# A change to a kernel

A Trainium2 kernel in raw Bass. Each change is traced through the code before it is run; then its result is given, and at the end why.

## The inputs

From the reference program:

~~~python
D_MODEL = 1024
BATCH = 1
SEQ = 1024
DEPTH = 1
N_MIXERS = 4
EPS = 1e-6
SB_HEADS = 16
SB_HEAD_DIM = D_MODEL // SB_HEADS
SB_WIDTH = SB_HEADS * SB_HEAD_DIM
SB_BLOCK = 128
HG_HEAD_DIM = 128
HG_WIDTH = D_MODEL
HG_HEADS = HG_WIDTH // HG_HEAD_DIM
HG_CHUNK = 64
M2_WIDTH = 2 * D_MODEL
M2_HEAD_DIM = 64
M2_HEADS = M2_WIDTH // M2_HEAD_DIM
M2_GROUPS = 8
M2_STATE = 128
M2_CONV = 4
M2_CHUNK = 128
M2_CONV_DIM = M2_WIDTH + 2 * M2_GROUPS * M2_STATE
M2_IN = M2_WIDTH + M2_CONV_DIM + M2_HEADS
RET_HEADS = 4
RET_QK_DIM = D_MODEL // RET_HEADS
RET_V_WIDTH = 2 * D_MODEL
RET_V_DIM = RET_V_WIDTH // RET_HEADS
RET_CHUNK = 128
RET_ROT_BASE = 10000.0
RET_IN = 2 * D_MODEL + 2 * RET_V_WIDTH
kernel_name = "hybrid_interleaved_sb_hgrn2_ssd_retention"
F32 = jnp.float32
_drawn_inputs = setup_inputs
def setup_inputs(seed: int = 0) -> dict:
    key = jax.random.key(seed)
    ks = jax.random.split(key, 24)
    nA, nB, nC, nD = (_layers_of(m) for m in range(N_MIXERS))
    def w(k, shape, fan_in):
        return jax.random.normal(k, shape, F32) * (fan_in ** -0.5)
    def gain(k, shape):
        return 1.0 + 0.02 * jax.random.normal(k, shape, F32)
    dt0 = jnp.exp(jax.random.uniform(ks[12], (nC, M2_HEADS), F32, math.log(1e-3), math.log(1e-1)))
    return {
        "x": jax.random.normal(ks[0], (BATCH, SEQ, D_MODEL), F32),
        "norm_g": gain(ks[1], (DEPTH, D_MODEL)),
        "sb_w_in": w(ks[2], (nA, D_MODEL, 4 * SB_WIDTH), D_MODEL),
        "sb_w_out": w(ks[3], (nA, SB_WIDTH, D_MODEL), SB_WIDTH),
        "hg_w_in": w(ks[4], (nB, D_MODEL, 4 * HG_WIDTH), D_MODEL),
        "hg_lb_logits": 0.5 * jax.random.normal(ks[5], (DEPTH, HG_WIDTH), F32),
        "hg_norm_g": gain(ks[6], (nB, HG_WIDTH)),
        "hg_w_out": w(ks[7], (nB, HG_WIDTH, D_MODEL), HG_WIDTH),
        "m2_w_in": w(ks[8], (nC, D_MODEL, M2_IN), D_MODEL),
        "m2_conv_w": w(ks[9], (nC, M2_CONV, M2_CONV_DIM), M2_CONV),
        "m2_conv_b": 0.02 * jax.random.normal(ks[10], (nC, M2_CONV_DIM), F32),
        "m2_dt_bias": dt0 + jnp.log(-jnp.expm1(-dt0)),
        "m2_a_log": jnp.log(jax.random.uniform(ks[13], (nC, M2_HEADS), F32, 1.0, 16.0)),
        "m2_d": gain(ks[14], (nC, M2_HEADS)),
        "m2_norm_g": gain(ks[15], (nC, M2_WIDTH)),
        "m2_w_out": w(ks[16], (nC, M2_WIDTH, D_MODEL), M2_WIDTH),
        "ret_w_in": w(ks[17], (nD, D_MODEL, RET_IN), D_MODEL),
        "ret_w_out": w(ks[18], (nD, RET_V_WIDTH, D_MODEL), RET_V_WIDTH),
        "final_g": gain(ks[19], (D_MODEL,)),
    }
def setup_inputs(seed=0):
    import zlib
    import numpy as np
    out = dict(_drawn_inputs(seed))
    spreads = {}
    factors = {'norm_g': 4.656, 'final_g': 2.838}
    for name, (base, spread) in spreads.items():
        noise = np.random.default_rng([zlib.crc32(name.encode()), seed]).standard_normal(out[name].shape)
        drawn = base * np.exp(spread * noise) if base else spread * noise
        out[name] = __import__('jax').numpy.asarray(drawn.astype(out[name].dtype))
    for name, factor in factors.items():
        out[name] = (out[name] * factor).astype(out[name].dtype)
    return out
~~~

## The kernel

This version passes the check below. Parts that the changes do not touch are left out, as marked.

~~~python
from contextlib import ExitStack
import concourse.bass as bass
from concourse import mybir
ALU = mybir.AluOpType
ACT = mybir.ActivationFunctionType
F32 = mybir.dt.float32
F32R = mybir.dt.float32r
U8 = mybir.dt.uint8
P = 128
D = 1024
S = 1024
HEADS = 16
HD = D // HEADS
PAIRS = HEADS // 2
KB = D // P
HALF = 512
GQ = HALF // P
SLOTS = 16
EPS = 1e-6
SCALE = HD ** -0.5
UNITS0 = 3
T_PER_PAIR, AV_PER_PAIR = 26, 24
# ... lines 23 to 36 left out
STEADY, LAST = plan(True), plan(False)
FIRST_SKIPS = 8
def t_base(p):
    if isinstance(p, int) and p == PAIRS:
        return t_base(PAIRS - 1) + T_PER_PAIR - 2
    return T_PER_PAIR * p + (2 - FIRST_SKIPS)
def av_base(p):
    return AV_PER_PAIR * p - FIRST_SKIPS
def is_last(p):
    return isinstance(p, int) and p == PAIRS - 1
def is_tail(p):
    return isinstance(p, int) and p == PAIRS
def is_first(p):
    return isinstance(p, int) and p == 0
def wait(eng, sem, value):
    if not isinstance(value, int) or value > 0:
        eng.wait_ge(sem, value)
def units_at(p, s):
    if isinstance(p, int) and (p == 0 and s < 4 or p == PAIRS and s >= 4):
        return []
    return (LAST if isinstance(p, int) and p >= PAIRS - 1 else STEADY)[s][1]
def av_at(p, s):
    if s > 0:
        return units_at(p, s - 1)
    return [] if is_first(p) else [(-1, -1, 1, 0, GQ - 1)]
def v_t_at(p, s):
    return None if isinstance(p, int) and p >= PAIRS - 1 else STEADY[s][0]
def proj_slots(p):
    return range(SLOTS // 2) if is_last(p) else range(SLOTS)
def proj_part(p, s):
    if is_last(p):
        return s // 4, 2 * (s % 4), 2 * (s % 4) + 1
    return (s % 4) // 2, 4 * (s % 2), 4 * (s % 2) + 3
def kind_of(p, s):
    return "g" if is_last(p) else "kvqg"[s // 4]
def evac_at(p, s):
    if s % 2 or is_tail(p) or (is_first(p) and s == 0):
        return None
    number = 2 * UNITS0 + 8 * p + s // 2 - 1
    if s == 0:
        return "g", 1, number
    if is_last(p):
        return ("g", s // 4 - 1, 2 * UNITS0 + 8 * p + s // 4 - 1) if s in (4, 8) else None
    return kind_of(p, s - 1), ((s - 1) % 4) // 2, number
def gate_at(p, s):
    evac = evac_at(p, s)
    if not evac or evac[0] != "g":
        return None
    return evac[1], 2 * p - 1 if s == 0 else 2 * p + evac[1]
PROLOGUE = (("k", 0), ("v", 0), ("k", 1), ("v", 1), ("q", 0), ("q", 1))
X_ACT = [(3, 0), (3, 1), (6, 0), (7, 0), (6, 1), (7, 1)]
X_DVE = [(0, 0), (1, 0), (2, 0), (0, 1), (1, 1), (2, 1), (4, 0), (5, 0), (4, 1), (5, 1)]
X_SCALED = {piece: (of, at + 1) for of, pieces in enumerate((X_DVE, X_ACT)) for at, piece in enumerate(pieces)}
XT_BEHIND = 3
WARM_UP = 34
BANKS = 5
LAST_TILE = 2 * KB - 1
PIECES = (slice(0, HALF // 2), slice(HALF // 2, HALF))
ACT_COLS = 344
def pieces_of(n):
    return PIECES if n == LAST_TILE else (slice(0, HALF),)
PARTIAL_TILES = 3
ORDER = [*range(PARTIAL_TILES, KB), *range(PARTIAL_TILES), *range(KB, 2 * KB)]
EARLY = [(n, b) for n in [*range(PARTIAL_TILES), *ORDER[:BANKS]] for b in range(PAIRS - 1)]
EARLY_BY_SLOT = {(PAIRS - 1, s): n for s, n in zip(range(8, 16), (7, 3, 2, 2, 4, 3, 4, 3))}
EARLY_BY_SLOT |= {(PAIRS, s): 4 for s in range(5)}
X_COUNT = [sum(ORDER[m] >= PARTIAL_TILES for m in range(at % 4, at + 1, 4)) for at in range(2 * KB)]
PARTIAL_SLOTS = (8, 11, 13)
WO_RING = 4
WO_BY_SLOT = {1: (0,), 2: (1,), 3: (2,), 4: (3,), 5: (4,), 6: (5,), 7: (6,), 9: (7,)}
LATE_LO = 8
WO_TAIL = {1: (8, 9), 2: (10,), 3: (11,), 4: (12, 13)}
WO_AFTER = (14, 15)
LATE_GATES = {1: 0, 10: 4, 11: 8}
def z_offset(i):
    return 2 * P if P * (i + 1) == HALF + P else 0
def stick_breaking_layer(nc, x, norm_g, w_in, w_out, final_g, out):
    o_hi_dram = nc.dram_tensor("o_hi_scratch", [PAIRS, P, S], F32).ap()
    o_lo_dram = nc.dram_tensor("o_lo_scratch", [PAIRS, P, S], F32).ap()
    with ExitStack() as ctx:
        def sb(name, shape, dt=F32):
            return ctx.enter_context(nc.sbuf_tensor(name, shape, dt))
        def ps(name, shape, dt=F32):
            return ctx.enter_context(nc.psum_tensor(name, shape, dt))
        def sem(name):
            return ctx.enter_context(nc.semaphore(name))
        hT = sb("hT", [P, 2, KB, S], F32R)
        arena = sb("arena", [P, 2, 4, 2 * S], F32R)
        w_raw = sb("w_raw", [P, 2, HALF])
        a_g = [sb("a_group0", [P, GQ, HALF]), sb("a_group1", [P, GQ, S])]
        aT = sb("aT", [P, 2, 2, HALF], F32R)
        aT_pad = sb("aT_pad", [P, 2, 2 * P], F32R)
# ... lines 129 to 139 left out
        newton = sb("newton", [P, KB])
        eps_col = sb("eps_col", [P, 1])
        with nc.sbuf_tensor("w_split", [P, 2, 2, KB, P], F32R) as w_split:
# ... lines 143 to 147 left out
        def x_piece(b, part):
            return x_blocks[b][:, part * HALF:(part + 1) * HALF]
        def q_of(par, hh):
            return arena[:, par, 0, hh * S:(hh + 1) * S]
        def k_of(par, hh, swapped):
            return arena[:, par, 2 if swapped else 1, hh * S:(hh + 1) * S]
        def v_of(par):
            return arena[:, par, 3, :].rearrange("p (b x d) -> p b x d", b=KB, x=4)
        def w_out_of(half, hl):
            return arena[:, half, 2 * hl:2 * hl + 2, :].rearrange("p a (b n) -> p (a b) n", n=HALF)
# ... lines 158 to 181 left out
        qk_hi = sem("qk_hi")
        qk_split = sem("qk_split")
# ... lines 184 to 217 left out
        out_ready = sem("out_ready")
        out_ready_act = sem("out_ready_act")
        last_rough = sem("last_rough")
        stored = [sem(f"stored{b}") for b in range(2)]
# ... lines 222 to 224 left out
        def wait_wo(eng, n):
            eng.wait_ge(wo_loaded[n % WO_RING], 16 * (n // WO_RING + 1))
            eng.wait_ge(z_ready, SLOTS * (PAIRS - 1 + n // KB))
        def wait_values(eng, n):
            if n % KB >= KB // 2:
                eng.wait_ge(av_done, AV_PER_PAIR * (PAIRS - 1 + n // KB))
        def wo_lo_part(engine, n):
            engine.tensor_tensor(w_out_of(n // KB, 1)[:, n % KB, :], wo_raw[:, n % WO_RING, :],
                                 w_out_of(n // KB, 0)[:, n % KB, :].bitcast(F32), ALU.subtract
                                 ).then_inc(wo_ready, 1)
        def home_of(n):
            return w_raw[:, n, :] if n < 2 else stage[:, n - 2, :]
        def squares_of(n, piece):
            column = n if piece == 0 else KB
            return ssq[:, column:column + 1]
        y_half = a_g[1][:, :, :].rearrange("p a (b n) -> p (a b) n", b=2)
        def y_of(n):
            return y_half[:, n, :] if n < KB else gate[:, (n % 2) * HALF:(n % 2 + 1) * HALF]
        def out_of(b):
            return [stage[:, 0, :], stage[:, 1, :]] if b % 2 else [oT[:, 0:HALF], oT[:, HALF:S]]
        last_out = stage[:, :, :].rearrange("p a n -> p (a n)")
        def split_of(p, half):
            if is_tail(p):
                cols = slice(half * HALF, (half + 1) * HALF)
                return hT[:, 0, PAIRS - 1, cols], hT[:, 1, PAIRS - 1, cols]
            return o_split[:, 0, :], o_split[:, 1, :]
        def load_x_block(eng, b):
            eng.dma_start(x_blocks[b], x[b * P:(b + 1) * P, :]).then_inc(x_loaded[b], 16)
        def over_pairs(eng, slot, last_slot=6):
            for s in range(SLOTS):
                slot(0, 0, s)
            with eng.Fori(0, (PAIRS - 2) // 2) as two:
                for odd in range(2):
                    for s in range(SLOTS):
                        slot(two * 2 + (1 + odd), 1 - odd, s)
            for s in range(SLOTS):
                slot(PAIRS - 1, 1, s)
            for s in range(last_slot + 1):
                slot(PAIRS, 0, s)
        @block.sync
        def _(sp):
            wo_v = w_out.rearrange("(b p) n -> b p n", p=P)
            def load_w(n, half, buf, columns):
                wait(sp, w_ready, n - 1)
                sp.dma_start(w_raw[:, buf, :], w_in[bass.ds(columns, 1), half, :, :]
                             .rearrange("a p n -> (a p) n")).then_inc(w_loaded[buf], 16)
            def swap_k(p, par):
                sp.wait_ge(qk_split, 4 * p + 2)
                wait(sp, z_ready, SLOTS * p - SLOTS)
                for hh in range(2):
                    for to in range(2):
                        sp.dma_start(k_of(par, hh, True)[HD * to:HD * to + HD, :].bitcast(F32),
                                     k_of(par, hh, False)[HD * (1 - to):HD * (1 - to) + HD, :].bitcast(F32)
                                     ).then_inc(k_swapped, 16)
# ... lines 279 to 289 left out
            def slot(p, par, s):
                if s % 4 < 2 and not (isinstance(p, int) and p >= PAIRS - 1):
                    m = s // 4
                    columns = p + (2 * KB + 1, 1, 3 * KB, KB + 2)[m]
                    load_w(2 * (UNITS0 + 1 + m) + 8 * p + s % 4, s % 4, s % 4, columns)
                if s in (3, 7) and not is_first(p) and not is_tail(p):
                    half = s // 4
                    sp.wait_ge(o_lo, 2 * p - 1 + half)
                    for dram, hl in ((o_hi_dram, 0), (o_lo_dram, 1)):
                        sp.dma_start(dram[bass.ds(p - 1, 1), :, half * HALF:(half + 1) * HALF]
                                     .rearrange("a p n -> (a p) n"),
                                     o_split[:, hl, :].bitcast(F32)).then_inc(o_stored, 16)
                if s == 5 and not (isinstance(p, int) and p >= PAIRS - 1):
                    swap_k(p + 1, 1 - par)
# ... lines 304 to 316 left out
            def load_wo(n):
                if n == 0:
                    sp.wait_ge(proj_done, 2 * UNITS0 + 8 * (PAIRS - 1))
                wait(sp, wo_ready, n - WO_RING + 1)
                sp.dma_start(wo_raw[:, n % WO_RING, :], wo_v[n % KB, :, (n // KB) * HALF:(n // KB + 1) * HALF]
                             ).then_inc(wo_loaded[n % WO_RING], 16)
            def load_o(half, b):
                cols = slice(half * HALF, (half + 1) * HALF)
                for dram, hl in ((o_hi_dram, 0), (o_lo_dram, 1)):
                    sp.dma_start(hT[:, hl, b, cols].bitcast(F32), dram[b, :, cols]).then_inc(o_loaded[half][b], 16)
            def load_xs(n):
                if n < 2:
                    sp.wait_ge(w_ready, 2 * UNITS0 + 2 + 8 * (PAIRS - 1))
                else:
                    sp.wait_ge(gate_ready, 2 * PAIRS - 3 + n)
                sp.dma_start(home_of(n), x[n * P:(n + 1) * P, 0:HALF]).then_inc(xs_loaded[n], 16)
            for n in range(WO_RING + 1):
                load_wo(n)
            slot(PAIRS - 1, 1, 3)
            load_wo(5)
            sp.wait_ge(proj_done, 2 * UNITS0 + 8 * (PAIRS - 1) + 1)
            sp.wait_ge(o_stored, 64 * (PAIRS - 2))
            for b in range(3):
                load_o(0, b)
            load_wo(6)
            for b in range(3, PAIRS - 2):
                load_o(0, b)
            sp.wait_ge(o_stored, 64 * (PAIRS - 2) + 32)
            load_o(0, PAIRS - 2)
            load_xs(0)
            load_wo(7)
            load_xs(1)
            slot(PAIRS - 1, 1, 7)
            sp.wait_ge(proj_done, 2 * UNITS0 + 8 * (PAIRS - 1) + 2)
            sp.wait_ge(o_stored, 64 * (PAIRS - 1))
            for b in range(PAIRS - 1):
                load_o(1, b)
                if b == 3:
                    load_xs(2)
            def load_x(n):
                wait(sp, y_sum, n - 3)
                if n == 0:
                    sp.wait_ge(t_done, t_base(PAIRS))
                if ORDER[n] < PARTIAL_TILES:
                    return
                b, nh = ORDER[n] % KB, ORDER[n] // KB
                sp.dma_start(a_g[0][:, n % 4, :], x[b * P:(b + 1) * P, nh * HALF:(nh + 1) * HALF]
                             ).then_inc(xr_loaded[n % 4], 16)
            for n in range(KB, KB + WO_RING):
                load_wo(n)
            sp.wait_ge(a_ready, SLOTS * PAIRS)
            sp.dma_start(rest[:, 1, 0:S], final_g.rearrange("(a n) -> a n", a=1).to_broadcast([P, S])
                         ).then_inc(fg_loaded, 16)
            for n in range(4):
                load_x(n)
            for n in range(KB + WO_RING, 2 * KB):
                load_wo(n)
            for n in range(4, 2 * KB):
                load_x(n)
            sp.wait_ge(out_ready, KB)
            sp.dma_start(out[S - P:S, ACT_COLS:S], last_out[:, ACT_COLS:S]).then_inc(stored[(KB - 1) % 2], 16)
        @block.tensor
        def _(pe):
            def project_pass(ring, bank, half, b, n):
                wl, hl = ((0, 0), (0, 1), (1, 0))[n]
                return nc.tensor.matmul(bank[:, :], w_split[:, ring, wl, b, :],
                                        hT[:, hl, b, half * HALF:(half + 1) * HALF],
                                        start=(b == 0 and n == 0), stop=(b == KB - 1 and n == 2))
            def project(ring, bank, half, b):
                for n in range(3):
                    mm = project_pass(ring, bank, half, b, n)
                return mm
            def transpose_v(t_index, t_bank, half_index, buf):
                pe.wait_ge(stage_ready, half_index + 1)
                wait(pe, t_lo, t_index - 1)
                for b in range(GQ):
                    last = nc.tensor.transpose(t_ps[t_bank][:, b * P:(b + 1) * P],
                                               stage[:, buf, b * P:(b + 1) * P], ident[:, :])
                last.then_inc(t_done, 1)
            def transpose_x(n):
                half, b = n // KB, n % KB
                wait(pe, xt_lo, n - 3)
                for i in range(4):
                    scaled, count = X_SCALED[4 * half + i, b // GQ]
                    pe.wait_ge((x_scaled, x_scaled_act)[scaled], count)
                    last = nc.tensor.transpose(z_banks[n % 4][:, i * P:(i + 1) * P],
                                               x_blocks[4 * half + i][:, b * P:(b + 1) * P], ident[:, :])
                last.then_inc(xt_done, 1)
# ... lines 405 to 410 left out
            def project_first():
                for part in range(2):
                    pe.wait_ge(w_hi, part + 1)
                    for b in range(GQ * part, GQ * part + GQ):
                        pe.wait_ge(xt_hi, b + 1)
                        project_pass(0, proj_ps, 0, b, 0)
                        if b % GQ:
                            pe.wait_ge(xt_lo, b)
                            project_pass(0, proj_ps, 0, b - 1, 1)
                            if part == 0:
                                transpose_x(b + 3)
                    pe.wait_ge(xt_lo, GQ * part + GQ)
                    project_pass(0, proj_ps, 0, GQ * part + GQ - 1, 1)
                    if part == 0:
# ... lines 425 to 429 left out
            for h, (kind, half) in enumerate(PROLOGUE):
# ... lines 431 to 447 left out
                if h == 1:
                    pe.wait_ge(w_ready, 2 * unit + 2)
                    for b in range(GQ, KB):
                        mm = project_pass(unit % 2, o_ps, half, b, 2)
                mm.then_inc(proj_done, 1)
                if h in (2, 4):
                    transpose_v(h // 2 - 1, h // 2 - 1, h - 1, 1)
            early = list(EARLY)
            def project_out(n, b, piece=0):
                nh, tokens = n // KB, slice((n % KB) * P, (n % KB + 1) * P)
                at = ORDER.index(n) + piece
                cols = pieces_of(n)[piece]
                partial = n < PARTIAL_TILES and b < PAIRS - 1
                last = PAIRS - 2 if partial else KB - 1
                first = PAIRS - 1 if n < PARTIAL_TILES and not partial else 0
                if n == 0 and partial or n == ORDER[0] and b == KB - 1 or n == KB:
                    pe.wait_ge(wo_ready, n // KB * KB + b + 1)
                if n in (0, GQ) and b < PAIRS - 1:
                    pe.wait_ge(o_loaded[n // GQ][b], 32)
                if n == ORDER[0] and b == PAIRS - 1:
                    pe.wait_ge(o_lo, 2 * PAIRS)
                if b == first:
                    if n == 0 and partial:
                        pe.wait_ge(stage_ready, 2 * UNITS0 + 8 * (PAIRS - 1) + 2)
                    elif partial or at == 0:
                        pe.wait_ge(partial_sum, n)
                    elif at < BANKS:
                        pe.wait_ge(beta_ready, SLOTS * PAIRS)
                    else:
                        pe.wait_ge(y_sum, at - BANKS + 1)
                bank = proj_ps if partial else y_banks[at % BANKS]
                for m, (ol, wl) in enumerate(((0, 0), (0, 1), (1, 0))):
                    mm = nc.tensor.matmul(bank[:, cols], hT[:, ol, b, tokens], w_out_of(nh, wl)[:, b, cols],
                                          start=(b == first and m == 0), stop=(b == last and m == 2))
                if partial and b == last:
                    mm.then_inc(partial_done, 1)
                return mm
            def scores(p, par, s):
                hh, i = s // 8, s % 8
                width = P * (i + 1)
                if s == 0:
                    pe.wait_ge(qk_split, 4 * p + 4)
                    pe.wait_ge(k_swapped, 64 * p + 64)
                    if is_first(p):
                        pe.wait_ge(xt_lo, 2 * KB)
                wait(pe, beta_ready, SLOTS * p + s - 1)
                z, q, first = z_ps[s % 2], q_of(par, hh)[:, i * P:(i + 1) * P], z_offset(i)
                for c in range(0, first + width, HALF):
                    c0, c1 = max(c, first), min(c + HALF, first + max(width, 2 * P))
                    for swapped in (False, True):
                        mm = nc.tensor.matmul(z[:, c0:c1], q, k_of(par, hh, swapped)[:, c0 - first:c1 - first],
                                              start=not swapped, stop=swapped)
                mm.then_inc(z_ready, 1)
            def project_part(p, s):
                half, b0, b1 = proj_part(p, s)
                unit = 0 if is_last(p) else s // 4
                if half == 0:
                    pe.wait_ge(w_ready, 2 * UNITS0 + 8 * p + 2 * unit + b0 // 4 + 1)
                if b0 == 0:
                    pe.wait_ge(stage_ready, 2 * UNITS0 + 8 * p + 2 * unit + half - (is_first(p) and s == 0))
                for b in range(b0, b1 + 1):
                    mm = project((UNITS0 + unit) % 2, proj_ps, half, b)
                if b1 == KB - 1:
                    mm.then_inc(proj_done, 1)
            def slot(p, par, s):
                q_late = is_first(p) and s == 0
                if q_late:
                    project_part(p, s)
                if not is_tail(p):
                    for block in {0: (s, s + 1), 1: ()}.get(s % 8, (s,)):
                        scores(p, par, block)
                if v_t_at(p, s) is not None:
                    t = v_t_at(p, s)
                    transpose_v(t_base(p) + t, t % 2, 2 * UNITS0 + 8 * p + 2 + (s == 8), int(s == 8))
                if not is_tail(p) and s in proj_slots(p) and not q_late:
                    project_part(p, s)
                if isinstance(p, int):
                    for _ in range(EARLY_BY_SLOT.get((p, s), 0)):
                        project_out(*early.pop(0))
                for t, av, ahh, grp, j in av_at(p, s):
                    apar = 1 - par if s < 5 else par
                    pe.wait_ge(t_lo, t_base(p) + t + 1)
                    if j == 0:
                        group = {1: -1, 5: 0, 9: 1, 13: 2}[s]
                        wait(pe, o_summed, 4 * p + group)
                    rel = max(0, j - GQ * grp)
                    for hl in range(2):
                        if rel == GQ - 1:
                            c, moving = HALF - 2 * P, aT_pad[:, hl, :]
                        else:
                            c = rel * P
                            moving = aT[:, av % 2, hl, c:HALF]
                        mm = nc.tensor.matmul(o_ps[:, c:HALF], v_of(apar)[:, j, 2 * ahh:2 * ahh + 2, :]
                                              .rearrange("p x d -> p (x d)"), moving,
                                              start=(j == 0 and hl == 0),
                                              stop=(j == GQ * (grp + 1) - 1 and hl == 1))
                    mm.then_inc(av_done, 1)
                for t, av, thh, grp, j in units_at(p, s):
                    wait(pe, t_lo, t_base(p) + t - 1)
                    if j == 0:
                        pe.wait_ge(a_ready, SLOTS * p + (0 if s < 4 else 4 * (s // 4)))
                    for i2 in range(max(0, j - GQ * grp), GQ):
                        last = nc.tensor.transpose(t_ps[t % 2][:, i2 * P:(i2 + 1) * P],
                                                   a_g[grp][:, i2, j * P:(j + 1) * P], ident[:, :])
                    last.then_inc(t_done, 1)
# ... lines 553 to 555 left out
            for n in ORDER:
                for piece in range(len(pieces_of(n))):
                    for b in range(PAIRS - 1 if n in [*ORDER[:BANKS], *range(PARTIAL_TILES)] else 0, KB):
                        mm = project_out(n, b, piece)
                    mm.then_inc(y_done, 1)
        @block.scalar
        def _(act):
# ... lines 563 to 567 left out
            def root(cols, ready, count):
                act.wait_ge(ready, count)
                nc.scalar.activation(rstd[:, cols], ssq[:, cols], ACT.Abs_reciprocal_sqrt, scale=1.0 / D,
                                     bias=eps_col[:, :]).then_inc(root_ready, 1)
            nc.scalar.activation(newton[:, 0:1], eps_col[:, :], ACT.Abs_reciprocal_sqrt).then_inc(table_loaded, 1)
            def square_x(n, b):
                act.wait_ge(x_loaded[b], 16)
                wait(act, x_squared, n)
                nc.scalar.activation(oT[:, :], x_blocks[b], ACT.Square,
                                     accum_out=ssq[:, b:b + 1]).then_inc(x_squared, 1)
            def hi_x(n):
                half, b = n // KB, n % KB
                act.wait_ge(xt_done, n + 1)
                nc.scalar.activation(hT[:, 0, b, half * HALF:(half + 1) * HALF], z_banks[n % 4][:, :],
                                     ACT.Copy, scale=g_col[:, b:b + 1]).then_inc(xt_hi, 1)
            square_x(0, 0)
            square_x(1, 2)
            act.wait_ge(x_squared_dve, 2)
            root(slice(0, 4), x_squared, 2)
            def scale_x(pieces):
                for b, part in pieces:
                    nc.scalar.activation(x_piece(b, part), x_piece(b, part), ACT.Copy, scale=rstd[:, b:b + 1]
                                         ).then_inc(x_scaled_act, 1)
# ... lines 591 to 597 left out
            act.wait_ge(x_squared_dve, 3)
            root(slice(4, 8), x_squared, 5)
            act.wait_ge(rstd_ready, 6)
            scale_x(X_ACT[2:])
            def v_hi(par, half, t_index, t_bank):
                act.wait_ge(t_done, t_index + 1)
                nc.scalar.activation(v_of(par)[:, GQ * half:GQ * half + GQ, 0:4:3, :],
                                     t_ps[t_bank][:, :].rearrange("p (b x d) -> p b x d", b=GQ, x=2),
                                     ACT.Copy).then_inc(t_hi, 1)
            def to_stage(bank, h, buf):
                act.wait_ge(proj_done, h + 1)
                nc.scalar.activation(stage[:, buf, :], bank[:, :], ACT.Copy).then_inc(stage_ready, 1)
            for h, (kind, half) in enumerate(PROLOGUE):
                if h in (2, 4):
                    act.wait_ge(qk_split, h // 2)
                if h in (3, 5):
                    act.wait_ge(t_done, h // 2)
                to_stage((proj_ps, o_ps)[h % 2], h, h % 2)
                if h == 0:
                    for n in range(KB, 2 * KB):
                        hi_x(n)
                if h in (3, 5):
                    v_hi(0, h // 2 - 1, h // 2 - 1, h // 2 - 1)
            def heads_hi(kind, par, half):
                cols = slice(half * HALF, (half + 1) * HALF)
                for hh in range(2):
                    rows = slice(HD * hh, HD * hh + HD)
                    to = q_of(par, hh) if kind == "q" else k_of(par, hh, False)
                    last = nc.scalar.activation(to[rows, cols], stage[rows, half, :], ACT.Copy)
                last.then_inc(qk_hi, 1)
            def split_hi_w(ring, part, unit):
                act.wait_ge(proj_done, 2 * unit - 2)
                act.wait_ge(w_loaded[part], 16 * unit + 16)
                nc.scalar.activation(w_split[:, ring, 0, 4 * part:4 * part + 4, :],
                                     w_raw[:, part, :].rearrange("p (b n) -> p b n", b=4), ACT.Copy
                                     ).then_inc(w_hi, 1)
            act.wait_ge(w_hi, 2 * UNITS0 + 2)
            def slot(p, par, s):
                evac = evac_at(p, s)
                if evac:
                    kind, half, h = evac
                    if kind == "g" and (s == 0 or not is_last(p)):
                        act.wait_ge(qk_split, 4 * p + (4 if s == 0 else 7 + half))
                    elif kind == "v":
                        act.wait_ge(qk_split, 4 * p + 5 + half)
                    elif kind == "q":
                        act.wait_ge(t_done, t_base(p) + STEADY[8 if half else 6][0] + 1)
                    elif is_first(p):
                        act.wait_ge(qk_split, 3 + half)
                    else:
                        act.wait_ge(gate_ready, 2 * p - 1 + half)
                    to_stage(proj_ps, h, half)
                    if kind in "kq":
                        act.wait_ge(stage_ready, h + 1)
                        heads_hi(kind, 1 - par, half)
                if gate_at(p, s):
                    half, number = gate_at(p, s)
                    act.wait_ge(stage_ready, evac[2] + 1)
                    wait(act, o_gated, number - 1)
                    nc.scalar.activation(gate[:, half * HALF:(half + 1) * HALF], stage[:, half, :],
                                         ACT.Sigmoid).then_inc(gate_sig, 1)
                if s % 4 == 1 and av_at(p, s - 1) and (not is_tail(p) or s < 9):
                    _, av, ohh, grp, _ = av_at(p, s - 1)[-1]
                    act.wait_ge(av_done, av_base(p) + av + 1)
                    if ohh == 0:
                        wait(act, o_lo, 2 * p - 1 + grp)
                    rows = slice(HD * ohh, HD * ohh + HD)
                    other = slice(HD - HD * ohh, 2 * HD - HD * ohh)
                    nc.scalar.activation(oT[rows, grp * HALF:(grp + 1) * HALF], o_ps[other, :],
                                         ACT.Copy).then_inc(o_shift, 1)
                for t, av, _, grp, j in (units_at(p, s - 1) if s else av_at(p, 0)):
                    rel = max(0, j - GQ * grp)
                    act.wait_ge(t_done, t_base(p) + t + 1)
                    wait(act, av_done, av_base(p) + av - 1)
                    to = aT_pad[:, 0, P:2 * P] if rel == GQ - 1 else aT[:, av % 2, 0, rel * P:HALF]
                    nc.scalar.activation(to, t_ps[t % 2][:, rel * P:HALF], ACT.Copy).then_inc(t_hi, 1)
                if s in (2, 6) and not is_first(p):
                    half = s // 4
                    act.wait_ge(o_gated, 2 * p - 1 + half)
                    if not is_tail(p):
                        wait(act, o_stored, 64 * (p - 1) + 32 * half)
                    nc.scalar.activation(split_of(p, half)[0], oT[:, half * HALF:(half + 1) * HALF],
                                         ACT.Copy).then_inc(o_hi, 1)
                if is_tail(p):
                    return
                hh, i = s // 8, s % 8
                width, grp, first = P * (i + 1), i // GQ, z_offset(i)
                act.wait_ge(z_ready, SLOTS * p + s + 1)
                wait(act, a_ready, SLOTS * p + s - 1)
# ... lines 687 to 690 left out
                if v_t_at(p, s) is not None:
                    t = v_t_at(p, s)
                    v_hi(1 - par, s // 8, t_base(p) + t, t % 2)
                if s % 4 in (1, 2) and not is_last(p):
                    split_hi_w((UNITS0 + 1 + s // 4) % 2, s % 4 - 1, UNITS0 + 4 * p + s // 4 + 1)
                if is_last(p):
# ... lines 697 to 700 left out
            over_pairs(act, slot)
            for at, n in enumerate(ORDER):
                for piece, cols in enumerate(pieces_of(n)):
                    act.wait_ge(y_sum, at + piece + 1)
                    wait(act, y_squared, at + piece)
                    nc.scalar.activation(rest[:, 0, cols], y_of(n)[:, cols], ACT.Square,
                                         accum_out=squares_of(n, piece)).then_inc(y_squared, 1)
                if n >= KB:
                    b = n - KB
                    act.wait_ge(y_squared, at + piece + 1)
                    act.wait_ge(base_ready, b + 1 + piece)
                    nc.scalar.activation(rstd[:, b:b + 1], squares_of(n, piece), ACT.Abs_reciprocal_sqrt, scale=1.0 / D,
                                         bias=mean_sq[:, b:b + 1]).then_inc(root_ready, 1)
                    act.wait_ge(y_weighted, 2 * b + 1)
                    if b < KB - 1:
                        act.wait_ge(rstd_ready, 3 * (b + 3))
                        nc.scalar.activation(out_of(b)[0], out_of(b)[0], ACT.Copy, scale=rstd[:, b:b + 1]
                                             ).then_inc(out_ready_act, 1)
                        act.wait_ge(out_ready_act, b + 1)
                        act.dma_start(out[b * P:(b + 1) * P, 0:HALF], out_of(b)[0]).then_inc(stored[b % 2], 16)
                        act.wait_ge(out_ready, b + 1)
                        act.dma_start(out[b * P:(b + 1) * P, HALF:S], out_of(b)[1]).then_inc(stored[b % 2], 16)
                        continue
                    act.wait_ge(root_ready, 2 + KB)
                    nc.scalar.activation(last_out[:, 0:ACT_COLS], last_out[:, 0:ACT_COLS], ACT.Copy,
                                         scale=rstd[:, b:b + 1]).then_inc(last_rough, 1)
                    act.wait_ge(last_rough, 1)
                    act.wait_ge(rstd_ready, 3 * (b + 2) + 2)
                    nc.scalar.activation(last_out[:, 0:ACT_COLS], last_out[:, 0:ACT_COLS], ACT.Copy,
                                         scale=newton[:, b:b + 1]).then_inc(out_ready_act, 1)
                    act.wait_ge(out_ready_act, KB)
                    act.dma_start(out[S - P:S, 0:ACT_COLS], last_out[:, 0:ACT_COLS]).then_inc(stored[b % 2], 16)
            for odd in range(2):
                act.wait_ge(stored[odd], 16 * KB)
        @block.vector
        def _(dve):
            def split_hi_w(ring, part):
                nc.vector.tensor_copy(w_split[:, ring, 0, 4 * part:4 * part + 4, :],
                                      w_raw[:, part, :].rearrange("p (b n) -> p b n", b=4)).then_inc(w_hi, 1)
            def rsqrt(cols, n):
                r, m, t = rstd[:, cols], mean_sq[:, cols], newton[:, cols]
                nc.vector.tensor_scalar(m, ssq[:, cols], 1.0 / D, EPS, ALU.mult, ALU.add).then_inc(mean_ready, 1)
                dve.wait_ge(root_ready, n + 1)
                dve.wait_ge(mean_ready, n + 1)
                nc.vector.tensor_tensor(t, r, r, ALU.mult).then_inc(rstd_ready, 1)
                dve.wait_ge(rstd_ready, 3 * n + 1)
                nc.vector.scalar_tensor_tensor(t, t, -0.5, m, ALU.mult, ALU.mult).then_inc(rstd_ready, 1)
                dve.wait_ge(rstd_ready, 3 * n + 2)
                nc.vector.scalar_tensor_tensor(r, t, 1.5, r, ALU.add, ALU.mult).then_inc(rstd_ready, 1)
                dve.wait_ge(rstd_ready, 3 * n + 3)
            nc.vector.memset(aT_pad[:, :, 0:P].bitcast(F32), 0.0)
            nc.vector.memset(eps_col[:, :], EPS)
            nc.vector.memset(rest[:, :, S:S + 1], 0.0).then_inc(consts_ready, 1)
            def square_x(n, b):
                dve.wait_ge(x_loaded[b], 16)
                wait(dve, x_squared_dve, n)
                nc.vector.tensor_tensor_reduce(gate[:, :], x_blocks[b], x_blocks[b], 1.0, 0.0, ALU.mult, ALU.add,
                                               ssq[:, b:b + 1]).then_inc(x_squared_dve, 1)
            def scale_x(pieces):
                for b, part in pieces:
                    nc.vector.tensor_scalar(x_piece(b, part), x_piece(b, part), rstd[:, b:b + 1], None,
                                            ALU.mult).then_inc(x_scaled, 1)
            def lo_x(n):
                half, b = n // KB, n % KB
                cols = slice(half * HALF, (half + 1) * HALF)
                dve.wait_ge(xt_hi, n + 1)
                nc.vector.scalar_tensor_tensor(hT[:, 1, b, cols], z_banks[n % 4][:, :], g_col[:, b:b + 1],
                                               hT[:, 0, b, cols].bitcast(F32), ALU.mult, ALU.subtract
                                               ).then_inc(xt_lo, 1)
            def next_w(n):
                dve.wait_ge(w_loaded[n % 2], 16 * (n // 2 + 1))
                split_hi_w((n // 2) % 2, n % 2)
# ... lines 773 to 794 left out
            def heads_hi(kind, par, half, h, buf):
                dve.wait_ge(stage_ready, h + 1)
                cols = slice(half * HALF, (half + 1) * HALF)
                for hh in range(2):
                    rows = slice(HD * hh, HD * hh + HD)
                    to = q_of(par, hh) if kind == "q" else k_of(par, hh, False)
                    last = nc.vector.tensor_copy(to[rows, cols], stage[rows, buf, :])
                last.then_inc(qk_hi, 1)
            def heads_lo(kind, par, half, buf, count):
                dve.wait_ge(qk_hi, count)
                cols = slice(half * HALF, (half + 1) * HALF)
                for hh in range(2):
                    rows = slice(HD * hh, HD * hh + HD)
                    other = slice(HD - HD * hh, 2 * HD - HD * hh)
                    to = q_of(par, hh) if kind == "q" else k_of(par, hh, False)
                    last = nc.vector.tensor_tensor(to[other, cols], stage[rows, buf, :],
                                                   to[rows, cols].bitcast(F32), ALU.subtract)
                last.then_inc(qk_split, 1)
            def v_lo(par, half, t_index, t_bank):
                dve.wait_ge(t_hi, t_index + 1)
                blocks = slice(GQ * half, GQ * half + GQ)
                nc.vector.tensor_tensor(v_of(par)[:, blocks, 1:3, :],
                                        t_ps[t_bank][:, :].rearrange("p (b x d) -> p b x d", b=GQ, x=2),
                                        v_of(par)[:, blocks, 0:4:3, :].bitcast(F32), ALU.subtract
                                        ).then_inc(t_lo, 1)
# ... lines 820 to 834 left out
            def wo_hi_part(n):
                wait_wo(dve, n)
                nc.vector.tensor_copy(w_out_of(n // KB, 0)[:, n % KB, :], wo_raw[:, n % WO_RING, :]).then_inc(wo_hi, 1)
            def gate_product(half, number):
                dve.wait_ge(gate_sig, number + 1)
                cols = slice(half * HALF, (half + 1) * HALF)
                nc.vector.tensor_tensor(gate[:, cols], stage[:, half, :], gate[:, cols], ALU.mult
                                        ).then_inc(gate_ready, 1)
            def out_lo(p, half):
                dve.wait_ge(o_hi, 2 * p - 1 + half)
                hi, lo = split_of(p, half)
                nc.vector.tensor_tensor(lo, oT[:, half * HALF:(half + 1) * HALF], hi.bitcast(F32),
                                        ALU.subtract).then_inc(o_lo, 1)
# ... lines 848 to 865 left out
            def slot(p, par, s):
                if is_last(p):
                    heads_out(p, s)
                evac = evac_at(p, s)
                if evac:
                    kind, half, h = evac
                    if kind in "kq":
                        heads_lo(kind, 1 - par, half, half, 4 * p + 5 + half + (2 if kind == "q" else 0))
                if gate_at(p, s) and not is_last(p):
                    gate_product(*gate_at(p, s))
                if not is_last(p):
                    heads_out(p, s)
                if s in (2, 6) and not is_first(p) and not (is_last(p) and s == 6):
                    out_lo(p, s // 4)
                if is_tail(p):
                    for n in WO_TAIL.get(s, ()):
                        wo_hi_part(n)
                    return
                width = P * (s % 8 + 1)
                span = rest[:, s % 2, S - 1:(S - 1 - width if width < S else None):-1]
                if is_first(p) and s == 0:
                    dve.wait_ge(restart_ready, 1)
                dve.wait_ge(rest_ready, SLOTS * p + s + 1)
                nc.vector.tensor_tensor_scan(span, span, restart[:, S - 1:(S - 1 - width if width < S else None):-1],
                                             0.0, ALU.mult, ALU.max).then_inc(scan_done, 1)
                if v_t_at(p, s) is not None:
                    t = v_t_at(p, s)
                    v_lo(1 - par, s // 8, t_base(p) + t, t % 2)
                if is_last(p) and s == LATE_LO:
                    out_lo(p, 1)
                if is_last(p) and s in LATE_GATES:
                    gate_product(*gate_at(p, LATE_GATES[s]))
                if is_last(p):
                    for n in WO_BY_SLOT.get(s, ()):
                        dve.wait_ge(wo_hi, n + 1)
                        wait_values(dve, n)
                        wo_lo_part(nc.vector, n)
                if is_last(p) and s in PARTIAL_SLOTS:
                    n = PARTIAL_SLOTS.index(s)
                    dve.wait_ge(partial_done, n + 1)
                    dve.wait_ge(xs_loaded[n], 16)
                    nc.vector.tensor_tensor(home_of(n), proj_ps[:, :], home_of(n), ALU.add
                                            ).then_inc(partial_sum, 1)
            over_pairs(dve, slot)
            def weigh(b, half, cols=slice(0, HALF), whole=True):
                mm = nc.vector.tensor_tensor(out_of(b)[half][:, cols], y_of(b + KB * half)[:, cols],
                                             rest[:, 1, half * HALF + cols.start:half * HALF + cols.stop], ALU.mult)
                if whole:
                    mm.then_inc(y_weighted, 1)
            for at, n in enumerate(ORDER):
# ... lines 916 to 918 left out
                if n >= KB:
                    if b == 0:
                        dve.wait_ge(fg_loaded, 16)
                    wait(dve, stored[b % 2], 32 * (b // 2))
                    dve.wait_ge(y_sum, at)
                    weigh(b, 0)
                    dve.wait_ge(y_squared, ORDER.index(b) + 1)
                    nc.vector.tensor_scalar(mean_sq[:, b:b + 1], ssq[:, b:b + 1], 1.0 / D, EPS, ALU.mult, ALU.add
                                            ).then_inc(base_ready, 1)
                if n < PARTIAL_TILES:
# ... lines 929 to 932 left out
                if n >= KB:
                    wait(dve, y_squared, n - 1)
                for piece, cols in enumerate(pieces_of(n)):
                    dve.wait_ge(y_done, at + piece + 1)
                    nc.vector.tensor_tensor(y_of(n)[:, cols], y_banks[(at + piece) % BANKS][:, cols],
                                            addend[:, cols], ALU.add).then_inc(y_sum, 1)
                    if n < KB:
                        continue
                    dve.wait_ge(y_sum, at + piece + 1)
                    weigh(b, 1, cols, piece + 1 == len(pieces_of(n)))
                    if n == LAST_TILE and piece == 0:
                        dve.wait_ge(y_squared, at + 1)
                        dve.wait_ge(base_ready, b + 1)
                        nc.vector.scalar_tensor_tensor(mean_sq[:, b:b + 1], squares_of(n, 0), 1.0 / D,
                                                       mean_sq[:, b:b + 1], ALU.mult, ALU.add
                                                       ).then_inc(base_ready, 1)
                if n < KB:
                    continue
                r, t, total = rstd[:, b:b + 1], newton[:, b:b + 1], ssq[:, b:b + 1]
                dve.wait_ge(y_squared, at + piece + 1)
                dve.wait_ge(base_ready, b + 1 + piece)
                nc.vector.scalar_tensor_tensor(total, squares_of(n, piece), 1.0 / D, mean_sq[:, b:b + 1],
                                               ALU.mult, ALU.add).then_inc(total_ready, 1)
                done = 3 * (b + 2)
                dve.wait_ge(root_ready, 2 + b + 1)
                dve.wait_ge(total_ready, b + 1)
                nc.vector.scalar_tensor_tensor(t, r, r, total, ALU.mult, ALU.mult).then_inc(rstd_ready, 1)
                dve.wait_ge(rstd_ready, done + 1)
                nc.vector.tensor_scalar(t, t, -0.5, 1.5, ALU.mult, ALU.add).then_inc(rstd_ready, 1)
                dve.wait_ge(rstd_ready, done + 2)
                dve.wait_ge(y_weighted, 2 * b + 2)
                if n == LAST_TILE:
                    nc.vector.tensor_scalar(last_out[:, ACT_COLS:S], last_out[:, ACT_COLS:S], r, t,
                                            ALU.mult, ALU.mult).then_inc(out_ready, 1)
                    continue
                nc.vector.tensor_tensor(r, r, t, ALU.mult).then_inc(rstd_ready, 1)
                dve.wait_ge(rstd_ready, done + 3)
                nc.vector.tensor_scalar(out_of(b)[1], out_of(b)[1], r, None, ALU.mult).then_inc(out_ready, 1)
        @block.gpsimd
        def _(pool):
            pool.dma_start(g_col[:, :], norm_g).then_inc(g_loaded, 16)
            nc.gpsimd.memset(ident[:, :], 0.0).then_inc(zeros_ready, 1)
            pool.wait_ge(zeros_ready, 1)
            nc.gpsimd.affine_select(out=ident[:, :], in_=ident[:, :], compare_op=ALU.not_equal, fill=1.0, base=0,
                                    pattern=[[-1, P]], channel_multiplier=1).then_inc(consts_ready, 1)
            nc.gpsimd.memset(restart[:, 0:S - P], 0)
            pool.wait_ge(consts_ready, 2)
            nc.gpsimd.tensor_copy(restart[:, S - P:S], ident[:, :]).then_inc(restart_ready, 1)
            def lo_w(n, ring, part):
                pool.wait_ge(w_hi, n + 1)
                to = w_split[:, ring, :, 4 * part:4 * part + 4, :]
                nc.gpsimd.tensor_tensor(to[:, 1], w_raw[:, part, :].rearrange("p (b n) -> p b n", b=4),
                                        to[:, 0].bitcast(F32), ALU.subtract).then_inc(w_ready, 1)
            for n in range(2 * UNITS0 + 2):
                if n == 0:
                    pool.wait_ge(x_scaled, 6)
                lo_w(n, (n // 2) % 2, n % 2)
            def wo_lo_late(n):
                pool.wait_ge(wo_hi, n + 1)
                wait_values(pool, n)
                wo_lo_part(nc.gpsimd, n)
            def slot(p, par, s):
                if s in (1, 5) and not is_first(p):
                    half = s // 4
                    pool.wait_ge(o_summed, 4 * p - 1 + half)
                    pool.wait_ge(gate_ready, 2 * p - 1 + half)
                    cols = slice(half * HALF, (half + 1) * HALF)
                    nc.gpsimd.tensor_tensor(oT[:, cols], oT[:, cols], gate[:, cols], ALU.mult
                                            ).then_inc(o_gated, 1)
                if is_tail(p):
                    for n in WO_TAIL.get(s, ()):
                        if n < KB + KB // 2:
                            wo_lo_late(n)
                    return
                i = s % 8
                width = P * (i + 1)
                a = a_g[i // GQ][:, i % GQ, 0:width]
                if is_first(p) and s == 0:
                    pool.wait_ge(consts_ready, 2)
                pool.wait_ge(beta_ready, SLOTS * p + s + 1)
                pool.wait_ge(scan_done, SLOTS * p + s + 1)
                nc.gpsimd.tensor_tensor(a, a, rest[:, s % 2, S + 1 - width:S + 1], ALU.mult
                                        ).then_inc(a_ready, 1)
                if s % 2 and not is_last(p):
                    part = s % 4 // 2
                    lo_w(2 * (UNITS0 + 4 * p + s // 4 + 1) + part, (UNITS0 + 1 + s // 4) % 2, part)
            over_pairs(pool, slot)
            for n in range(KB + KB // 2, 2 * KB):
                wo_lo_late(n)
def kernel(**inputs):
# ... lines 1023 to 1035 left out
    aps = {name: nc.dram_tensor(name, a.shape, F32, kind="ExternalInput").ap() for name, a in arrays.items()}
    out = nc.dram_tensor("out", [S, D], F32, kind="ExternalOutput").ap()
# ... lines 1038 to 1041 left out
~~~

## The check

Each version is built for the chip and then run in the instruction-level simulator with its race detector on. The run must end, and the outputs must be finite and agree with the reference within bounds. A version can fail by a data race, a semaphore race, a deadlock, NaN or inf, wrong values, a read of memory that it has not written, or a refusal by the build. The simulator fills memory that was never written with NaN and refuses most reads of bytes that still belong to an earlier tile.

## Change 1, to the kernel above

~~~diff
--- before.py
+++ after.py
@@ -93,6 +93,7 @@
 LAST_TILE = 2 * KB - 1
 PIECES = (slice(0, HALF // 2), slice(HALF // 2, HALF))
 ACT_COLS = 344
+LAST_PIECES = (slice(ACT_COLS, 684), slice(684, S))
 def pieces_of(n):
     return PIECES if n == LAST_TILE else (slice(0, HALF),)
 PARTIAL_TILES = 3
@@ -373,8 +374,9 @@
                 load_wo(n)
             for n in range(4, 2 * KB):
                 load_x(n)
-            sp.wait_ge(out_ready, KB)
-            sp.dma_start(out[S - P:S, ACT_COLS:S], last_out[:, ACT_COLS:S]).then_inc(stored[(KB - 1) % 2], 16)
+            for piece, cols in enumerate(LAST_PIECES):
+                sp.wait_ge(out_ready, KB + piece)
+                sp.dma_start(out[S - P:S, cols], last_out[:, cols]).then_inc(stored[(KB - 1) % 2], 16)
         @block.tensor
         def _(pe):
             def project_pass(ring, bank, half, b, n):
@@ -486,10 +488,12 @@
                 hh, i = s // 8, s % 8
                 width = P * (i + 1)
                 if s == 0:
-                    pe.wait_ge(qk_split, 4 * p + 4)
+                    pe.wait_ge(qk_split, 4 * p + (3 if is_first(p) else 4))
                     pe.wait_ge(k_swapped, 64 * p + 64)
                     if is_first(p):
                         pe.wait_ge(xt_lo, 2 * KB)
+                if is_first(p) and s == GQ:
+                    pe.wait_ge(qk_split, 4)
                 wait(pe, beta_ready, SLOTS * p + s - 1)
                 z, q, first = z_ps[s % 2], q_of(par, hh)[:, i * P:(i + 1) * P], z_offset(i)
                 for c in range(0, first + width, HALF):
@@ -510,16 +514,13 @@
                 if b1 == KB - 1:
                     mm.then_inc(proj_done, 1)
             def slot(p, par, s):
-                q_late = is_first(p) and s == 0
-                if q_late:
-                    project_part(p, s)
                 if not is_tail(p):
                     for block in {0: (s, s + 1), 1: ()}.get(s % 8, (s,)):
                         scores(p, par, block)
                 if v_t_at(p, s) is not None:
                     t = v_t_at(p, s)
                     transpose_v(t_base(p) + t, t % 2, 2 * UNITS0 + 8 * p + 2 + (s == 8), int(s == 8))
-                if not is_tail(p) and s in proj_slots(p) and not q_late:
+                if not is_tail(p) and s in proj_slots(p):
                     project_part(p, s)
                 if isinstance(p, int):
                     for _ in range(EARLY_BY_SLOT.get((p, s), 0)):
@@ -616,6 +617,8 @@
                 if h == 0:
                     for n in range(KB, 2 * KB):
                         hi_x(n)
+                if h == 2:
+                    nc.scalar.activation(newton[:, 0:1], eps_col[:, :], ACT.Sigmoid)
                 if h in (3, 5):
                     v_hi(0, h // 2 - 1, h // 2 - 1, h // 2 - 1)
             def heads_hi(kind, par, half):
@@ -731,7 +734,7 @@
                     act.wait_ge(out_ready_act, KB)
                     act.dma_start(out[S - P:S, 0:ACT_COLS], last_out[:, 0:ACT_COLS]).then_inc(stored[b % 2], 16)
             for odd in range(2):
-                act.wait_ge(stored[odd], 16 * KB)
+                act.wait_ge(stored[odd], 16 * (KB + odd))
         @block.vector
         def _(dve):
             def split_hi_w(ring, part):
@@ -962,8 +965,9 @@
                 dve.wait_ge(rstd_ready, done + 2)
                 dve.wait_ge(y_weighted, 2 * b + 2)
                 if n == LAST_TILE:
-                    nc.vector.tensor_scalar(last_out[:, ACT_COLS:S], last_out[:, ACT_COLS:S], r, t,
-                                            ALU.mult, ALU.mult).then_inc(out_ready, 1)
+                    for cols in LAST_PIECES:
+                        nc.vector.tensor_scalar(last_out[:, cols], last_out[:, cols], r, t,
+                                                ALU.mult, ALU.mult).then_inc(out_ready, 1)
                     continue
                 nc.vector.tensor_tensor(r, r, t, ALU.mult).then_inc(rstd_ready, 1)
                 dve.wait_ge(rstd_ready, done + 3)
~~~

### Trace

1. The diff, hunk by hunk.
 - Constants: `LAST_PIECES = (slice(344, 684), slice(684, 1024))`.
 - SP tail: one store of `last_out[:, 344:1024]` becomes two, waiting `out_ready` at 8 and 9, each adding 16 to `stored[1]`.
 - PE `scores`: for pair 0 the `qk_split` wait drops from 4 to 3 at s=0; a wait for 4 is added at s == GQ (4).
 - PE `slot`: `q_late` is removed, so at (0,0) `project_part` follows the scores.
 - ACT prologue: at h == 2 a Sigmoid of `eps_col` into `newton[:, 0:1]`, without a semaphore.
 - ACT end: `stored[odd]` wait becomes 16*(8+odd).
 - DVE end: the last `tensor_scalar` is split in two, each incrementing `out_ready`.

2. Counts of `out_ready`. Tiles b=0..6 increment once each (7), then the last tile twice: 8 and 9. SP waits 8 for columns 344:684 and 9 for 684:1024. ACT waits `b + 1` up to 7. The DVE runs in order and completes in order, so 8 means the first piece. The slices cover 344 to 1024 without a gap. No mismatch.

3. Counts of `stored`. `stored[0]` receives b=0,2,4,6, two DMAs each: 8*16 = 128. `stored[1]` receives b=1,3,5, two each, 96; then b=7: ACT's one and SP's two, 48; total 144 = 16*9. The waits are 128 and 144. The mid-run wait `wait(dve, stored[b % 2], 32 * (b // 2))` at b=7 is 96, already met before the b=7 stores can issue: they need `out_ready` 8 or `out_ready_act` 8, both behind the weigh of b=7 on DVE. The totals agree.

4. Do the two DVE pieces need the same waits? Both read `r`, `t` as pointer scalars, written under `rstd_ready` done+2 and `root_ready`, waited for already. They touch disjoint columns of `last_out`. ACT scales 0:344. The pieces are disjoint from those, and `y_weighted` 2b+2 precedes. Operands are fp32 SBUF with two [P,1] fp32 scalars, as before. Closed by the disjoint slices.

5. Sigmoid at h == 2. It writes `newton[:, 0:1]` and reads `eps_col`. Previous writer of column 0: the ACT Abs_reciprocal_sqrt with `table_loaded`, and DVE `rsqrt(slice(0,4))`, which writes `t = newton[:, cols]` twice and reads it. Is ACT ordered after DVE's last use? ACT executes `act.wait_ge(rstd_ready, 6)` before `scale_x(X_ACT[2:])`, ahead of the prologue. `rsqrt(cols, 0)` increments `rstd_ready` to 3 and `rsqrt(cols, 1)` to 6. The read of `t` in the third op of n=0 ends at 3. So 6 covers both, and all writes of column 0 by DVE. Later writers: DVE `newton[:, b:b+1]` at b=0 near the end, which waits `root_ready` and `y_squared`, both ACT increments far later in ACT order. ACT is strict FIFO by the Trainium skill, but in-order issue is not completion; `root_ready` 3 comes from an ACT instruction hundreds of instructions after, and many ACT increments in between are waited on by DVE.
 Is ACT's own earlier Abs_reciprocal_sqrt write ordered with this same-engine write? The first has `.then_inc(table_loaded, 1)`, and its waiter is left out; DVE's write to column 0 must have been ordered behind it, presumably by that semaphore or `root_ready`. With `rstd_ready` 6 waited on, that carries over. Is `eps_col` written and seen? ACT already read it in the same activation; its memset comes before `consts_ready`, and the wait lies in the omitted start. It is used by `root` with the same operand. Sigmoid is also used in the kernel, so the table exists.

6. The table effect: Sigmoid at h=2 loads a table set; later functions are Copy, which the skill says is in every set. The omitted beta step may use Sigmoid. Only speed changes.

7. PE order at pair 0, slot 0. Formerly `project_part(0,0)` first, then scores 0 and 1. Its waits: `w_ready >= 6 + 0 + 0 + 0 + 1 = 7`, and for b0=0 `stage_ready >= 6 - 1 = 5` when (first, s=0); this expression is unchanged. Stage 5 means h=4 was evacuated from `proj_ps` (h even uses `proj_ps`, h odd uses `o_ps`). h=4 is number five, so the bank `proj_ps` is free at 5. Part (0,0) writes `proj_ps` half 0, blocks 0..3. Good.
 `w_split` ring (3+0)%2=1: prior reader units are 1 (v) and ring 1; `w_ready` 7 covers the refill. Unchanged.

8. Does moving projection later deadlock? Scores 0 and 1 at s=0 need `qk_split` 3, `k_swapped` 64, `xt_lo` 16, and `beta_ready` (s-1 ≤ 0, none). `qk_split` in the prologue: kinds k0, k1, q0, q1 give 1..4 in DVE order. 3 needs stage h=4 (q half 0), whose projection was already issued. `k_swapped` 64 needs `qk_split` 2. None depends on project_part(0,0). PE previously gave `proj_done` 7 only at s=1 for half 0 (b1 == 7), after scores 1 anyway. ACT's wait at s=2 for h = 6+0+1-1 = 6 needs `proj_done` 7, issued by PE at s=1. No cycle.

9. Does `qk_split` 3 cover the q reads of scores before s == 4? q half 0 is columns 0:512, so blocks i=0..3, `q[:, i*P:(i+1)*P]`. Scores use block s with i = s%8. Blocks 0 and 1 run at slot 0; slot 1 none; 2, 3, 4 at their slots. Block 4 reads columns 512:640 and waits 4. Later blocks 8..11 use half 0, all behind. k reads: columns 0:width, up to P*(i+1), or max(width, 2P); k halves 0 and 1 complete by 2. Count 3 must mean k0,k1,q0: PROLOGUE order is k0,v0,k1,v1,q0,q1, so q half 0 is third if DVE does them in that order. DVE's prologue loop is partly left out (773 to 794, 820 to 834). ACT's `act.wait_ge(qk_split, h // 2)` at h=4 waits 2 for buffer 0 reuse, and `3 + half` in slot agrees with that order.

10. PSUM banks of the scores. `z_ps` is shared with `z_banks`; `xt_lo` 16 covers x transposes. Could `z_ps[0..1]` alias the banks `o_ps` or `t_ps` still being evacuated? The prologue uses `proj_ps` and `o_ps`, named separately; the allocations are in omitted lines, and z's use with only `qk_split` 4 previously implied q1's evacuation from `o_ps`. If `z_ps` is a view over the four `z_banks` (two tensors of two banks), with `proj_ps`, `o_ps`, `t_ps` x2, that makes 8 banks. No overlap follows, since 4+4 = 8.

11. What else did the wait for 4 guard in pair 0? It guaranteed h=5's stage read by DVE done. Consumers after s=0: `transpose_v` at slots where `v_t_at(0,s)` is set, waiting `stage_ready` 2*3+2 = 8 and more, so after h=7. `project_part` s=1 has b0=4 and no stage wait; s=2 half 1, b0=0, waits `stage_ready` 6+0+1 = 7, meaning h=6 evacuated. ACT's evacuation of h=6 into `stage[:, 0]` waits `qk_split` 3+0 = 3; h=7 into `stage[:, 1]` waits 4. `o_ps`: h=5 left it in ACT order before; AV matmuls in pair 0 begin at `av_at` s=5 (units_at s≥4), reading after scores of s=4 waited 4. `w_split` ring 0 for q1 is read on PE earlier in order.

12. What does ACT do with z earlier? ACT at slot 0 waits `z_ready` 1 after the prologue, in program order after to_stage h=5, so it sees nothing early. DVE likewise in program order. The `rest_ready` write to `rest[:, 0]` is ACT's. The scores' start at 3 only runs PE ahead. Could q half 1's heads_hi/lo writes on DVE into `q_of(0,hh)` columns 512:1024 collide with PE reads? Reads are columns 0:512: disjoint.
 The wait `4*p + 3` for later pairs is unchanged at 4; `is_first(p) and s == GQ` is an int test, and `scores` receives block as s, so block 4 at slot 4 triggers it.

13. Ordering of `proj_ps` at slot 0 when late: `stage_ready` 5 is met earlier; `proj_done` 7 counts after h=5's 6. Nothing else writes `proj_ps`.

14. Forecast: every count was rederived and agrees. The riskiest new access is the Sigmoid write to `newton[:, 0:1]`, closed by `act.wait_ge(rstd_ready, 6)`; next is the q read at `qk_split` 3, closed by the wait for 4 at block 4. The omitted DVE prologue leaves some residue. The version is expected to pass.

Verdict before the run: it passes the check (chance of passing: 85 in 100).

### Result

The version failed with a semaphore race.

~~~text
SemaphoreRace: Activation (I-3416) increments semaphore 126:qk_hi from 4 to 5 and is not ordered after DVE (I-4926)'s wait for it >= 4, which can be met by DVE (I-4924) (incremented it to 4) and also by this update: on hardware the wait may pass after either.
~~~

## Trying a fix

The wait for 4 is the DVE's in `heads_lo`, likely for the prologue's last q half; the DVE supplied the fourth `qk_hi` itself. The increment from 4 to 5 is ACT's first `heads_hi`, for k half 0 at pair 0, slot 2. ACT waits there for `proj_done` 7 and, through `3 + half`, `qk_split` 3. The PE gives `proj_done` 7 at slot 1. Before the change its slot 0 had waited for `qk_split` 4, signalled after the DVE's wait. `4 * p + (3 if is_first(p) else 4)` removed that path, and the new PE wait comes only at block 4. Step 11 saw ACT's wait for 3 but weighed only the stage buffer. The repair can put ACT's increment behind `qk_split` 4; waiting on ACT leaves the early scores alone.

~~~diff
--- before.py
+++ after.py
@@ -647,5 +647,5 @@
                         act.wait_ge(t_done, t_base(p) + STEADY[8 if half else 6][0] + 1)
                     elif is_first(p):
-                        act.wait_ge(qk_split, 3 + half)
+                        act.wait_ge(qk_split, 4)
                     else:
                         act.wait_ge(gate_ready, 2 * p - 1 + half)
~~~

The fourth `qk_split` follows the DVE's wait for `qk_hi` 4, so ACT's fifth increment is ordered behind it. Half 1 already waited for 4. No cycle is expected: before change 1, ACT's slot 0 already depended on that count through `z_ready`. Two other shared counters recounted, `w_hi` and `stored`, keep their order. The remaining risk is a hazard in the left-out prologue that the PE's old wait also covered. Chance of passing: 88 in 100.

The patched version passed the check.

The pass confirms that `qk_split` 4 is order enough for ACT's increment, also where the left-out prologue was only inferred; the patched version was not run on a chip. It is a cure: ACT's evacuation of k half 0 now waits for the DVE's last prologue split. Raising the PE's wait again would also order it, but give up the early scores.

## Why change 1 failed

An increment that another engine's wait does not count but that could meet it must be ordered after that wait or after the increments it counted; the rule is the check's. Formerly `z_ready` 1 and 2 also carried the order to ACT. Harm on a chip is unclear: the Trainium skill's VectorE page calls an unguarded same-engine read after write unsafe, yet in its measurements one intervening DVE op removed the staleness, and the helpers place one between each copy and its reader.

The trace in hindsight. Step 12 went wrong: "The scores' start at 3 only runs PE ahead." It checked z and the columns of q, and assumed that the PE's wait protected the PE alone. `act.wait_ge(z_ready, SLOTS * p + s + 1)` had carried `qk_split` 4 on to ACT.

Step 11 quoted the decisive line, "waits `qk_split` 3+0 = 3", but tested it only for reuse of `stage[:, 0]`. Its "8 and more" for `transpose_v` was loose, harmlessly: `half_index` is 8, and `pe.wait_ge(stage_ready, half_index + 1)` waits for 9. Step 8 found `proj_done` 7 behind the scores and used that only against deadlock.

No step counted `qk_hi`. The printed `last.then_inc(qk_hi, 1)` in both engines' `heads_hi` shows its two incrementers, and following h = 6 from `to_stage` into `heads_hi` would have exposed the lost order.

Step 6's "later functions are Copy" was too broad, harmlessly: the gates later use `ACT.Sigmoid` and the output tail `ACT.Square`. Step 10's sum of 4 + 4 banks rested on assumed allocations and proved nothing. The last step's "every count was rederived" was false, since `qk_hi` was not.

To carry over. When a wait is lowered, list the engines that were ordered through it by later semaphores, and for each semaphore those engines share with another incrementer (here `qk_hi`) check that every increment is still ordered after the waits that it could meet but that do not count it, or after the increments those waits count.
